# Two-layer encoder with modulated FFNs, two attentions, pooling and gated merging

A Trainium2 kernel in Tile, and a series of changes to it. Each change is traced through the code, then its result is given.

Each layer runs a feed-forward block, a mixer and a second feed-forward block on 512 tokens of width 1024. Float32 operands are split into a rounded high part and a low remainder, and matmuls accumulate the partial products in the PSUM tags `acc` and `mm`. In `proj_qk`, queries and keys are normalised, transposed by head pair and stored so that two matmuls in `logits` give the high-high, high-low and low-high products of one head. Modulation rows are loaded by DMA, wait in `loaded` and are reduced into `modc` by later dots, while `later` places deferred work by an estimate of TensorE time in `pe[0]`. Dependencies tracked on tiles, slot counts per tag and explicit `issue_after` edges order the engines.

## The inputs

The reference program's inputs, by name, type and shape:

~~~text
x: float32 [1, 512, 1024]
c: float32 [1, 1024]
w_ada: float32 [2, 1024, 9216]
b_ada: float32 [2, 9216]
norm_gain: float32 [2, 3, 1024]
ffn_w_gate: float32 [2, 2, 1024, 2816]
ffn_w_up: float32 [2, 2, 1024, 2816]
ffn_w_down: float32 [2, 2, 2816, 1024]
w_in: float32 [2, 1024, 6664]
qk_gain: float32 [2, 4, 64]
rel_bias: float32 [2, 8, 257]
forget_bias: float32 [2, 8]
w_pool: float32 [2, 4, 128, 128]
pool_scale: float32 [2, 512]
w_branch: float32 [2, 3, 512, 1024]
w_out: float32 [2, 1024, 1024]
~~~

## The kernel

This version passes the check below. Parts that the changes do not touch are left out, as marked.

~~~python
import contextlib
import numpy as np
import concourse.bass as bass
import concourse.tile as tile
from concourse import mybir
from concourse.masks import make_identity
F32 = mybir.dt.float32
F32R = mybir.dt.float32r
I32 = mybir.dt.int32
AF = mybir.ActivationFunctionType
ALU = mybir.AluOpType
AX = mybir.AxisListType
P = 128
T = 512
D = 1024
KD = D // P
FF = 2816
KF = FF // P
L = 2
H = 8
HD = 64
NT = T // P
EPS = 1e-6
NEG = -1e30
BIG = 3.0e38
WINDOWS = (2, 4, 8, 16)
FVOFF = (0, 128, 384, 768)
FVLEN = 1280
def encoder_kernel(tc, xT, c, w_ada, b_ada, gains, w_gate, w_up, w_down, w_qkv, w_f, w_ubg,
# ... lines 30 to 32 left out
    def open_pool(**kw):
        p = tc.tile_pool(**kw)
        pools.append(p)
        return p.__enter__()
# ... lines 37 to 42 left out
    NB, NRAW = 17, 2
    def nm(s):
        uid[0] += 1
        return f"{s}_{uid[0]}"
    def st(shape, dt, tag, bufs):
        return sb.tile(shape, dt, tag=tag, bufs=bufs, name=nm(tag))
    WIDE, ENTRY, NARROW = 0, 8, 16
# ... lines 50 to 66 left out
    def acc(shape=(P, T)):
        return ps.tile(list(shape), F32, tag="acc", bufs=4, name=nm("acc"))
    def mmt(shape=(P, T)):
        return ps.tile(list(shape), F32, tag="mm", bufs=4, name=nm("mm"))
    def blk(tag, dt=F32R):
        bufs = {"xv": 4, "v2": 4, "b": NB}[tag]
        return st([P, 2, T], dt, tag, bufs)
    def t1(cols=T):
        return st([P, cols], F32, "t1", 2)
    def t2(cols=T):
        return st([P, cols], F32, "t2", 3)
    pe = [0.0]
# ... lines 79 to 81 left out
        def __init__(self, due, fn, group=None):
            self.due, self.fn, self.group = due, fn, group
        def run(self):
            fn, self.fn = self.fn, None
            if fn is not None:
                fn()
    def later(delay, fn, group=None):
        t = Task(pe[0] + delay, fn, group)
        tasks.append(t)
        return t
# ... lines 92 to 104 left out
    def triple(o, lh, ll, rh, rl, start, stop):
        poll()
        mm(o, lh, rh, start=start, stop=False)
        mm(o, lh, rl, start=False, stop=False)
        mm(o, ll, rh, start=False, stop=stop)
        pe[0] += 3.0 * max(o.shape[-1], 256) / T
# ... lines 111 to 117 left out
    ident = cp.tile([P, P], F32, name="ident")
    make_identity(nc, ident)
    ones = cp.tile([P, P], F32, name="ones")
    nc.vector.memset(ones, 1.0)
    silc = [st([P, D], F32, "b", NB)]
    sil_dram = dr.tile([1, D], F32, name="sil_dram")
# ... lines 124 to 142 left out
    badac = cp.tile([P, L, 9, KD], F32, name="badac")
    nc.sync.dma_start(badac, b_ada)
    gainc = cp.tile([P, L, 3, KD], F32, name="gainc")
    nc.sync.dma_start(gainc, gains)
    qkgc = cp.tile([P, L, 4], F32, name="qkgc")
    psc = cp.tile([P, L, 4], F32, name="psc")
    fbc = cp.tile([H, L], F32, name="fbc")
    icnt = cp.tile([P, 4, 16], F32, name="icnt")
    qg8 = cp.tile([P, L, 4], F32, name="qg8")
    def late_inputs():
        for tile_, src in ((qkgc, qk_gain), (psc, pool_scale), (fbc, fbias), (icnt, inv_cnt)):
            nc.sync.dma_start(tile_, src)
        nc.sync.dma_start(sil_dram, crow)
        nc.vector.tensor_scalar(qg8, qkgc, HD ** -0.5, None, op0=ALU.mult)
    hhi = cp.tile([P, KD, T], F32R, name="hhi")
    hlo = cp.tile([P, KD, T], F32R, name="hlo")
    x_dram = dr.tile([4, P, 2 * T], F32, name="x_dram")
    fv_dram = [dr.tile([H, FVLEN], F32, name=f"fv_dram{l}") for l in range(L)]
    last = {}
    @contextlib.contextmanager
    def after(what):
        if what in last:
            with tc.issue_after(last[what]):
                yield
        else:
            yield
    modc, apre = badac, gainc
    def mod_step(l, j, d, tag="raw"):
        raw = st([P, D], F32, tag, {"v2": 4, "raw": NRAW, "b": NB, "pta": 1}[tag])
        with after("dma"):
            (nc.gpsimd if hold[0] else nc.sync).dma_start(raw, w_ada[l, j, d])
        return lambda: mod_dot(raw, l, j, d)
# ... lines 175 to 187 left out
    KINDS = (0, 1, 2, 3, 4, 5, 7, 6, 8)
# ... lines 189 to 194 left out
    def mod_pop(behind=1):
        mod_flush(behind)
        if mod_ptr[0] < len(mod_queue):
            loaded.append(mod_step(*mod_queue[mod_ptr[0]], mod_tag[0]))
            mod_ptr[0] += 1
    def mod_due(l, j, count):
        return min(len(mod_queue), (l * 9 + KINDS.index(j)) * 8 + count - 16)
    def mod_flush(behind=0):
        while len(loaded) > behind:
            loaded.pop(0)()
    def mod_need(l, j, count=KD):
        due = mod_due(l, j, count)
        while mod_ptr[0] < due:
            mod_pop(2)
        while mod_ptr[0] - len(loaded) < due:
            loaded.pop(0)()
    MOD_RATE = [1.0]
# ... lines 212 to 216 left out
    def behind(engine):
        if engine in gate:
            with tc.issue_after(gate[engine]):
                yield
        else:
            yield
    def side_work(side=True):
        if hold[0]:
            return
# ... lines 226 to 230 left out
        elif side and in_ffn[0] and mod_tag[0] != "raw":
            mod_credit[0] += MOD_RATE[0]
            while mod_credit[0] >= 1.0:
                mod_credit[0] -= 1.0
                mod_pop()
    def wchunk(src, shape, side=True, spare=None, lo_eng=None, place=WIDE):
        lo_eng = lo_eng or nc.vector
        if not rear[0]:
# ... lines 239 to 269 left out
    def rsqrt(v, n):
        return list(rsqrt_steps(v, n))[-1]
    def xd(d):
        return x_blocks[d // 2][:, d % 2, :]
    HALF = T // 2
    class Norm:
# ... lines 276 to 313 left out
        def back(self, hs, bank):
            self.back_start(hs, bank)
            while self.pieces[hs]:
                self.pieces[hs].pop(0)()
        def back_start(self, hs, bank):
# ... lines 319 to 337 left out
            for d in range(KD):
                later(STEP * d, lambda d=d: self.pieces[hs].pop(0)() if len(self.pieces[hs]) == KD - d else None)
    def split_to(hi, lo, src):
        nc.scalar.copy(hi, src)
        nc.vector.tensor_tensor(lo, src, hi.bitcast(F32), op=ALU.subtract)
    def k_outer(chunk_src, nch, lhs_rhs, before_last=None):
        if before_last is None:
            parts, nheld = [(None, slice(0, T), [acc() for _ in range(4)])], 2
        else:
            parts = [(hs, slice(hs * HALF, (hs + 1) * HALF), [b((P, HALF)) for _ in range(4)])
                     for hs, b in enumerate((mmt, acc))]
            nheld = 3
        def go(part, j, chunks):
            _, cols, accs = part
            for c, hi, lo in chunks:
# ... lines 353 to 372 left out
        for part in parts:
# ... lines 374 to 377 left out
            for j in range(4):
                go(part, j, held[-last_:])
                yield j, part[0], part[2][j]
    def residual_tail(d, hs, acc_j, gate, nxt):
        cols = slice(0, T) if hs is None else slice(hs * HALF, (hs + 1) * HALF)
        x = xd(d)[:, cols]
# ... lines 384 to 391 left out
    STEP = 3
    T_FIRST, T_STEP = 40, 16
    T_FIRST1, T_STEP1 = 8, 7
    FIRST, SECOND = slice(0, HALF), slice(HALF, T)
    def minus(o, a, b):
        nc.vector.tensor_tensor(o, a, b, op=ALU.subtract)
    class Blocks:
        def __init__(self, xa=None, bias=None):
            self.xa, self.bias = xa, bias
            self.full, self.parts = [None] * 4, [None] * 4
            steps = ((self.h, 0), (self.h, 2), (self.t1_t3, 0), (self.split, 0), (self.t2_t4, 0), (self.split, 2))
            self.todo = [lambda fn=fn, i=i + m: fn(i) for m in range(2) for fn, i in steps]
        def schedule(self, start, step):
            count = len(self.todo)
            for i in range(count):
                later(start + step * i, lambda i=i: self.todo.pop(0)() if len(self.todo) == count - i else None)
        def finish(self):
            while self.todo:
                self.todo.pop(0)()
# ... lines 411 to 422 left out
        def t1_t3(self, m):
            b1, b2 = self.full[m], self.full[m + 2]
            minus(b1[:, :, FIRST], b1[:, :, SECOND], b1[:, :, FIRST])
            minus(b1[:, :, SECOND], b2[:, :, SECOND], b1[:, :, SECOND])
        def t2_t4(self, m):
            b1, b2 = self.full[m], self.full[m + 2]
            minus(b2[:, :, SECOND], b2[:, :, SECOND], b1[:, :, FIRST])
            minus(b2[:, :, FIRST], b2[:, :, FIRST], b2[:, :, SECOND])
        def split(self, q):
            self.parts[q] = blk("b"), blk("b")
            split_to(*self.parts[q], self.full[q])
# ... lines 434 to 440 left out
    class Seven:
        def __init__(self, srcs, place, vtag="v2", stag="pta"):
            top, low = srcs
            self.place, self.stag = place, stag
            self.u = st([P, 2, 4, P], F32, "raw", NRAW)
            self.v = st([P, 2, 4, P], F32, vtag, {"v2": 4, "b": NB}[vtag])
            for tile_, parts in ((self.u, (low[:, :4], top[:, :4])), (self.v, (low[:, 4:], top[:, 4:]))):
                side_work()
                for i, part in enumerate(parts):
                    last["dma"] = nc.sync.dma_start(tile_[:, i], part).ins
        def put(self, name, pair, src):
            setattr(self, name, pair)
            act_(lambda: nc.scalar.copy(pair[0], src))
            vec_(lambda: nc.vector.tensor_tensor(pair[1], src, pair[0].bitcast(F32), op=ALU.subtract))
        def s1(self):
            vec_(lambda: nc.vector.tensor_tensor(self.u[:, 0], self.u[:, 0], self.v[:, 0], op=ALU.add))
        def a11(self):
            self.put("a", duo((4, P), "w", self.place), self.u[:, 1])
        def s234(self):
            vec_(lambda: nc.vector.tensor_tensor(self.u[:, 1], self.u[:, 0], self.u[:, 1], op=ALU.subtract))
            self.s34 = st([P, 2, 4, P], F32, self.stag, {"v2": 4, "pta": 1}[self.stag])
            s2 = self.u[:, 1].unsqueeze(1).to_broadcast([P, 2, 4, P])
            vec_(lambda: nc.vector.tensor_tensor(self.s34, self.v, s2, op=ALU.subtract))
        def pair12(self):
            self.put("p12", duo((2, 4, P), "ptb"), self.u)
        def second(self):
            self.put("b", duo((2, 4, P), "w", self.place), self.v)
        def pair34(self):
            self.put("p34", duo((2, 4, P), "ptb"), self.s34)
        def prepare(self, *last):
            for step in (self.s1, self.a11, self.s234, self.pair12) + (last or (self.second, self.pair34)):
                step()
        def left(self, name):
            if name == "A11":
                return [(self.a[0][:, k], self.a[1][:, k]) for k in range(4)]
            pair, i = {"A22": (self.b, 0), "A12": (self.b, 1), "S1": (self.p12, 0), "S2": (self.p12, 1),
                       "S3": (self.p34, 0), "S4": (self.p34, 1)}[name]
            return [(pair[0][:, i, k], pair[1][:, i, k]) for k in range(4)]
    order = {}
    def in_order(engine, fn):
        if engine in order:
            with tc.issue_after(order[engine]):
                order[engine] = fn().ins
        else:
            order[engine] = fn().ins
        return order[engine]
    act_ = lambda fn: in_order("act", fn)
    vec_ = lambda fn: in_order("vec", fn)
    def stretch(pairs, blocks, acts):
        srcs = [s for pair in pairs for s in pair]
        order.clear()
        todo = [Seven(srcs[n], ENTRY if n == 0 else NARROW) for n in range(2)]
        todo[0].prepare()
        tens = lambda o, a, b, op: vec_(lambda: nc.vector.tensor_tensor(o, a, b, op=op))
        snap = lambda o, src: act_(lambda: nc.scalar.copy(o, src))
        def use(up, half, part, silu, product):
            cols = slice(half * HALF, (half + 1) * HALF)
            if up:
                tens(product[:, cols], part, silu[:, cols], ALU.mult)
            else:
                act_(lambda: nc.scalar.activation(silu[:, cols], part, AF.Silu))
        def high(pr):
            a = blk("b")
            acts.append(a)
            snap(a[:, 0, :], pr)
            return a, pr
        def low(a, pr):
            tens(a[:, 1, :], pr, a[:, 0, :].bitcast(F32), ALU.subtract)
        before = None
        for n in range(len(srcs)):
            up = n % 2
            now = todo.pop(0)
            nxt = todo[0] if todo else None
            if n + 2 < len(srcs):
                todo.append(Seven(srcs[n + 2], NARROW))
            x, y, w = [(mmt if up else acc)((P, HALF)) for _ in range(3)]
            c = st([P, 3, HALF], F32, "v2", 4)
            if not up:
                silu = [t1(T), t1(T)]
            product = [t2(T), t2(T)] if up else [None, None]
            go = lambda o, left, right, start: add_product(o, now.left(left), blocks.operand(right), start)
            go(x, "A11", "B11", True)
            split = []
            if before:
                use(*before[0])
                use(*before[1])
                if not up:
                    split = [high(before[2][0])]
            snap(y, x)
            if n == len(srcs) - 1:
                cast_behind.extend([order["act"]] * 2)
            if split:
                split.append(high(before[2][1]))
                for pair in split:
                    low(*pair)
            if nxt:
                nxt.s1()
                nxt.a11()
                nxt.s234()
            go(w, "S1", "T1", True)
            snap(c[:, 2], w)
            go(x, "S2", "T2", False)
            snap(c[:, 0], x)
            if nxt:
                nxt.pair12()
            go(y, "A12", "B21", False)
            if nxt:
                nxt.second()
            go(x, "S3", "T3", False)
            snap(c[:, 1], x)
# ... lines 551 to 561 left out
        for pr in product:
            low(*high(pr))
    def apply(parts, func, **kw):
        o = t1(T)
        n = T // len(parts)
        for i, p in enumerate(parts):
            nc.scalar.activation(o[:, i * n:(i + 1) * n], p, func, **kw)
        return o
    class Ffn:
        def __init__(self, l, s):
            self.l, self.s, self.ms = l, s, 2 * s
            self.norm = self.early = None
        def gate_up(self, which, n, **kw):
            return wchunk((w_gate, w_up)[which][self.l, self.s, n], (KD, P), **kw)
        def prefetch(self, xtag):
            mod_need(self.l, 3 * self.ms + 1)
            self.norm = Norm(self.l, self.ms, xtag)
        def prefetch_weights(self):
            mod_need(self.l, 3 * self.ms)
            self.pre = [self.gate_up(0, 0, spare="ptb"), self.gate_up(1, 0, spare="ptb"), self.gate_up(0, 1, spare="b")]
        def unit(self, o, w, cols=slice(0, T), ks=range(KD)):
            for k in ks:
                triple(o[:, cols], w[0][:, k, :], w[1][:, k, :], hhi[:, k, cols], hlo[:, k, cols],
                       k == 0, k == KD - 1)
        def act(self, n, pg, pu, sg=None):
            if sg is None:
                sg = apply([pg], AF.Silu)
            pr = t2(T)
            parts = pu if isinstance(pu, list) else [pu]
            m = T // len(parts)
            for i, p in enumerate(parts):
                cols = slice(i * m, (i + 1) * m)
                nc.vector.tensor_tensor(pr[:, cols], p, sg[:, cols], op=ALU.mult)
            a = blk("b")
            split_to(a[:, 0, :], a[:, 1, :], pr)
            return a
        def run(self, nxt):
            l, s, ms = self.l, self.s, self.ms
            in_ffn[0] = True
            mod_tag[0] = "v2"
            parts = ((0, 6), (6, 8), (14, 8))
            for part, (f0, nf) in enumerate(parts):
                rear[0] = False
                acts = []
                n = 0
                if part == 0 and self.norm is None:
                    acts = self.start()
                    n = 3
                    blocks = Blocks()
                elif part == 0:
                    g0, u0, g1 = self.pre
                    pg, pu, pg1 = mmt(), mmt(), mmt()
                    for hs in range(2):
                        self.norm.back(hs, acc if hs else mmt)
                        cols = slice(hs * HALF, (hs + 1) * HALF)
                        if hs == 0:
                            later(FRONT1, lambda: self.norm.front(1, acc))
                            later(BACK1, lambda: self.norm.back(1, acc))
                        for k in range(KD):
                            self.unit(pg, g0, cols, (k,))
                            self.unit(pu, u0, cols, (k,))
                        self.unit(pg1, g1, cols)
                    u1 = self.gate_up(1, 1)
                    acts.append(self.act(0, pg, pu))
                    pu1 = mmt()
                    self.unit(pu1, u1)
                    acts.append(self.act(1, pg1, pu1))
                    n = 2
                    blocks = Blocks(self.norm.xa, modc[:, l, 3 * ms])
                opening = part == 0 and self.norm is None
                if part == 0:
                    blocks.schedule(*((T_FIRST, T_STEP) if opening else (T_FIRST1, T_STEP1)))
                direct = nf if opening else 0 if part else 4
                MOD_RATE[0] = 1.0 if opening else 0.0
                while n < direct:
                    if self.early is not None:
                        (g, u), self.early = self.early, None
                    else:
                        g, u = self.gate_up(0, f0 + n), self.gate_up(1, f0 + n)
                    pg, pu = mmt(), mmt()
                    self.unit(pg, g)
                    self.unit(pu, u)
                    acts.append(self.act(n, pg, pu))
                    n += 1
                if not opening:
                    blocks.finish()
                if n < nf:
                    stretch([[[w[l, s, f0 + m + i] for i in range(2)] for w in (w_gate, w_up)]
                             for m in range(n, nf, 2)], blocks, acts)
                MOD_RATE[0], rear[0] = 2.0, True
                for c0 in (0, T):
                    def src(c):
                        r0 = (f0 + 2 * c) * P
                        return w_down[l, s, r0:r0 + 2 * P, c0:c0 + T].rearrange("(k p) c -> p k c", p=P)
                    def ops(hi, lo, kt, j):
                        return (hi[:, j * P:(j + 1) * P], lo[:, j * P:(j + 1) * P],
                                acts[kt][:, 0, :], acts[kt][:, 1, :])
                    last = part == len(parts) - 1
                    if last and c0 == 0 and nxt is not None:
                        nxt.prefetch("v2")
                        mod_tag[0], MOD_RATE[0] = "b", 2.0
                    split = last and c0 > 0
                    hook = None
                    if split:
                        hook = nxt.prefetch_weights if nxt is not None else (lambda: None)
                    for j, hs, o in k_outer(src, nf // 2, ops, hook):
                        d = c0 // P + j
                        mod_need(l, 3 * ms + 2, c0 // P + 4)
                        residual_tail(d, hs, o, modc[:, l, 3 * ms + 2, d:d + 1], nxt if last else None)
                        if last and nxt is None:
                            cols = slice(0, T) if hs is None else slice(hs * HALF, (hs + 1) * HALF)
                            nc.sync.dma_start(out[:, d, cols], xd(d)[:, cols])
        def start(self):
            l = self.l
            ssum = st([P, T], F32, "ssum", 1)
            tiles = [sq[:, a, :] for sq in squares for a in range(2)]
            fold = nc.vector.tensor_tensor(ssum, tiles[0], tiles[1], op=ALU.add)
            for tile_ in tiles[2:]:
                fold = nc.vector.tensor_tensor(ssum, ssum, tile_, op=ALU.add)
            order.clear()
            order["vec"] = fold.ins
            pv = mmt((P, NT))
            for t in range(NT):
                mm(pv[:, t:t + 1], ssum[:, t * P:(t + 1) * P], ones[:, 0:1], start=True, stop=True)
            rows, chunks, tbs = {}, {}, {}
            def load(d):
                for j in range(2):
                    rows[j, d] = st([P, D], F32, "v2", 4)
                    nc.sync.dma_start(rows[j, d], w_ada[l, j, d])
                raw = st([P, 6, P], F32, "raw", NRAW)
                last["dma"] = nc.sync.dma_start(raw, w_first[d]).ins
                chunks[d] = raw, *duo((6, P))
            def dot(j, d):
                raw = rows.pop((j, d))
                m = modc[:, l, j, d:d + 1]
                vec_(lambda: nc.vector.tensor_tensor_reduce(out=raw, in0=raw, in1=silc[0], scale=1.0,
                                                            scalar=badac[:, l, j, d:d + 1], op0=ALU.mult,
                                                            op1=ALU.add, accum_out=m))
                if j == 1:
                    g = gainc[:, l, 0, d:d + 1]
                    act_(lambda: nc.scalar.activation(apre[:, l, 0, d:d + 1], m, AF.Identity, scale=g, bias=g))
            def cast(d):
                raw, hi, _ = chunks[d]
                act_(lambda: nc.scalar.copy(hi, raw))
            def rest(d, eng):
                raw, hi, lo = chunks[d]
                return eng.tensor_tensor(lo, raw, hi.bitcast(F32), op=ALU.subtract)
            def low(d):
                tb = tbs.pop(d)
                return vec_(lambda: nc.vector.tensor_tensor(hlo[:, d, :], tb, hhi[:, d, :].bitcast(F32),
                                                            op=ALU.subtract))
            load(0)
            dot(0, 0)
            cast(0)
            v = st([P, NT], F32, "nt_v4", 1)
            with tc.issue_after(order["vec"]):
                nc.vector.tensor_scalar(v, pv, 1.0 / D, EPS, op0=ALU.mult, op1=ALU.add)
            r = rsqrt(v, NT)
            dg = st([P, NT, P], F32, "ssum", 1)
            for t in range(NT):
                if t % 2:
                    act_(lambda: nc.scalar.activation(dg[:, t, :], ident, AF.Copy, scale=r[:, t:t + 1]))
                else:
                    vec_(lambda: nc.vector.tensor_scalar(dg[:, t, :], ident, r[:, t:t + 1], None, op0=ALU.mult))
            rb = mmt()
            mm(rb, ones, dg.rearrange("p a b -> p (a b)"), start=True, stop=True)
# ... lines 728 to 736 left out
            def low_products(d):
                _, hi, _ = chunks.pop(d)
                for o, i in units:
                    poll()
                    mm(o, hi[:, i, :], hlo[:, d, :], start=False, stop=d == KD - 1)
                    pe[0] += 1.0
# ... lines 743 to 767 left out
            return [self.act(n, *pgs[n]) for n in range(3)]
    def qkv_chunk(l, col, c, **kw):
        return wchunk(w_qkv[l, 2 * c * P:(2 * c + 2) * P, col * T:(col + 1) * T]
                      .rearrange("(k p) c -> p k c", p=P), (2, T), **kw)
    ahead = []
    def proj(l, col, evac, pre=None, norm=None):
        accs = [acc() for _ in range(NT)]
        def three(t, k, hi, lo):
            tk = slice(t * P, (t + 1) * P)
            triple2(accs[t], hhi[:, k, tk], hlo[:, k, tk], hi, lo, k == 0, k == KD - 1)
        if norm is not None:
            for hs in range(2):
                norm.back(hs, mmt)
                if hs == 0:
                    later(FRONT2, lambda: norm.front(1, mmt))
                    later(BACK2, lambda: norm.back(1, mmt))
                both = (2 * hs, 2 * hs + 1)
                for k in range(6):
                    hi, lo = pre[k // 2]
                    for t in both:
                        three(t, k, hi[:, k % 2, :], lo[:, k % 2, :])
                if hs == 0:
                    rest = qkv_chunk(l, col, 3)
                for t in both:
                    for kk in range(2):
                        three(t, 6 + kk, rest[0][:, kk, :], rest[1][:, kk, :])
                    evac(t, accs[t])
                yield
            return
        else:
            for c in range(2):
                if col == 3 and c == 1:
                    gate["scalar"], gate["vector"] = last["values cast"], last["values"]
                hi, lo = ahead.pop() if ahead else qkv_chunk(l, col, c)
                if col == 3 and c == 1:
                    gate.clear()
                for kk in range(2):
                    for t in range(NT):
                        three(t, 2 * c + kk, hi[:, kk, :], lo[:, kk, :])
                        yield
        held = [(c, *qkv_chunk(l, col, c)) for c in (2, 3)]
        for t in range(NT):
            if col == 2 and t == NT - 1:
                ahead.append(qkv_chunk(l, 3, 0))
            for c, hi, lo in held:
                for kk in range(2):
                    three(t, 2 * c + kk, hi[:, kk, :], lo[:, kk, :])
                    yield
            evac(t, accs[t])
    def triple2(o, lh, ll, rh, rl, start, stop):
        triple(o, lh, ll, rh, rl, start, stop)
    def proj_v(l, col, tag, res):
        vt = [None] * NT
        def evac(t, a):
            b = st([P, H, 2, HD], F32R, tag, 4)
            a3 = a.rearrange("p (h d) -> p h d", h=H)
            for odd in range(2):
                hi, lo = b[:, odd::2, odd, :], b[:, odd::2, 1 - odd, :]
                last["values cast"] = nc.scalar.copy(hi, a3[:, odd::2, :]).ins
                last["values"] = nc.vector.tensor_tensor(lo, a3[:, odd::2, :], hi.bitcast(F32), op=ALU.subtract).ins
            vt[t] = b
        yield from proj(l, col, evac)
        res.extend(vt)
    def proj_qk(l, col, gcol, is_q, res, pre=None, norm=None):
        lows = []
        qs = []
        def evac(t, a):
            if t == 0:
                qs.extend((st([P, NT, T], F32, "ptb", 2), st([P, NT, H], F32, "qss", 1)))
            qn, ss = qs
            nc.scalar.copy(qn[:, t, :], a)
            sq = t2(T)
            nc.scalar.activation(sq, qn[:, t, :], AF.Square)
            nc.vector.tensor_reduce(ss[:, t, :], sq.rearrange("p (h d) -> p h d", h=H), axis=AX.X, op=ALU.add)
        yield from proj(l, col, evac, pre, norm)
        qn, ss = qs
        norm_of = {}
        def first():
            v = st([P, NT * H], F32, "nt_v32", 2)
            nc.vector.tensor_scalar(v, ss.rearrange("p t h -> p (t h)"), 1.0 / HD, EPS, op0=ALU.mult, op1=ALU.add)
            norm_of["steps"] = rsqrt_steps(v, NT * H)
            next(norm_of["steps"])
        def step():
            norm_of["r"] = next(norm_of["steps"])
        def scale(t):
            q3 = qn[:, t, :].rearrange("p (h d) -> p h d", h=H)
            r = norm_of["r"][:, t * H:(t + 1) * H].unsqueeze(2).to_broadcast([P, H, HD])
            nc.vector.tensor_tensor(q3, q3, r, op=ALU.mult)
        def turn(p):
            pt = mmt()
            for t in range(NT):
                nc.tensor.transpose(pt[:, t * P:(t + 1) * P], qn[:, t, p * P:(p + 1) * P], ident)
            pe[0] += 2.2
            b = blk("b")
            if is_q:
                lows.append(blk("b"))
            first, second = slice(0, HD), slice(HD, P)
            for odd, (own, other) in enumerate(((first, second), (second, first))):
                dst = b[:, odd, :]
                gc = gcol[own, :]
                nc.scalar.activation(dst[own, :], pt[own, :], AF.Identity, scale=gc)
                low = dst[other, :]
                if is_q:
                    nc.gpsimd.dma_start(low.bitcast(F32), dst[own, :].bitcast(F32))
                    nc.gpsimd.memset(lows[p][other, odd, :].bitcast(F32), 0.0)
                    low = lows[p][own, odd, :]
                nc.vector.scalar_tensor_tensor(low, pt[own, :], gc, dst[own, :].bitcast(F32),
                                               op0=ALU.mult, op1=ALU.subtract)
            res.append((b, lows[p]) if is_q else b)
        todo = [first, step, step, step] + [lambda t=t: scale(t) for t in range(NT)]
        todo += [lambda p=p: turn(p) for p in range(4)]
        turns.append(todo)
        for n in range(8):
            later(PACE * n, lambda n=n: todo.pop(0)() if len(todo) == 12 - n else None)
        def ready(p):
            if len(todo) >= 4 - p:
                if heads[0] < (Q_GATE if is_q else K_GATE)[p]:
                    later(8, lambda: ready(p))
                else:
                    while len(todo) >= 4 - p:
                        todo.pop(0)()
        for p in range(4):
            later(TURN + (12 if col == 1 else 0) + 12 * p, lambda p=p: ready(p))
    turns = []
    heads = [2 * H]
    TURN = 52
    PACE = 5
    Q_GATE, K_GATE = (2, 3, 4, 5), (6, 7, 8, 9)
    def finish_turns(upto=3):
        for todo in turns:
            while len(todo) >= 4 - upto:
                todo.pop(0)()
    def forget(l):
        raw = st([P, KD, H], F32, "yl", 1)
        nc.sync.dma_start(raw, w_f[l])
        f2 = st([P, KD, 40], F32R, "ssum", 1)
        nc.gpsimd.memset(f2.bitcast(F32), 0.0)
        split_to(f2[:, :, :H], f2[:, :, 32:32 + H], raw)
        pf = mmt()
        for k in range(KD):
            poll()
            mm(pf[:40, :], f2[:, k, :], hhi[:, k, :], start=(k == 0), stop=False)
            mm(pf[:40, :], f2[:, k, :], hlo[:, k, :], start=False, stop=(k == KD - 1))
            pe[0] += 2.0
        z = t1(T)[:H, :]
        nc.scalar.copy(z, pf[32:32 + H, :])
        nc.vector.scalar_tensor_tensor(z, pf[:H, :], fbc[:, l:l + 1], z, op0=ALU.add, op1=ALU.add)
        a = t2(T)[:H, :]
        nc.vector.scalar_tensor_tensor(a, z, -1.0, z, op0=ALU.mult, op1=ALU.min)
        nc.scalar.activation(a, a, AF.Exp)
        nc.vector.tensor_scalar(a, a, 1.0, None, op0=ALU.add)
        nc.scalar.activation(a, a, AF.Ln)
        nc.vector.scalar_tensor_tensor(z, z, 0.0, a, op0=ALU.min, op1=ALU.subtract)
        cum = t2(T)[:H, :]
        nc.vector.tensor_tensor_scan(cum, z, z, 0.0, op0=ALU.add, op1=ALU.bypass)
        fv = st([H, 768], F32, "strip", 2)
        fz = st([H, T], F32, "ssum", 1)
        for i in range(NT):
            n = (i + 1) * P
            o = fv[:, FVOFF[i]:FVOFF[i] + n] if i < 3 else fz
            nc.vector.tensor_scalar(o, cum[:, :n], -1.0, cum[:, i * P:i * P + 1], op0=ALU.mult, op1=ALU.add)
        nc.sync.dma_start(fv_dram[l][:, :768], fv)
        nc.sync.dma_start(fv_dram[l][:, 768:], fz)
        yield
    def causal(dg):
        nc.gpsimd.affine_select(dg, dg, pattern=[[-1, P]], base=0, channel_multiplier=1,
                                compare_op=ALU.is_ge, fill=NEG)
    def strip_a(l, h):
        s = st([P, 768], F32, "strip", 2)
        nc.sync.dma_start(s[:, :T], rel[l, h])
        yield
        nc.gpsimd.memset(s[0:64, T - 64:T], NEG)
        r = [s[:, T - (i + 1) * P:T] for i in range(NT)]
        yield r
# ... lines 942 to 945 left out
        nc.sync.dma_start(s, fv_dram[l][h:h + 1, :768].broadcast_to([P, 768]))
        yield
        r = [s[:, FVOFF[i]:FVOFF[i] + (i + 1) * P] for i in range(3)]
        for i in range(3):
            causal(r[i][:, i * P:(i + 1) * P])
        yield r
        z = st([P, T], F32, "ssum", 1)
        nc.sync.dma_start(z, fv_dram[l][h:h + 1, 768:].broadcast_to([P, T]))
        yield r
        causal(z[:, 3 * P:])
        yield r + [z]
    def attention(qs, ks, vs, strip, ys, filler, budget, group):
        open_pt = {}
        def logits(h, i, strips):
            p, off = divmod(h, 2)
            (q, ql), k = qs[p], ks[p]
            odd = h % 2
            n = (i + 1) * P
            s = mmt()
            mm(s[:, :n], q[:, odd, i * P:(i + 1) * P], k[:, odd, :n], start=True, stop=False)
            mm(s[:, :n], ql[:, odd, i * P:(i + 1) * P], k[:, odd, :n], start=False, stop=True)
            lg = t1(T)[:, :n]
            mx = st([P, 1], F32, "mx", 4)
            nc.vector.tensor_tensor_reduce(out=lg, in0=s[:, :n], in1=strips[i], scale=-1.0, scalar=BIG,
                                           op0=ALU.add, op1=ALU.min, accum_out=mx)
            pr = t2(T)[:, :n]
            sm = st([P, 1], F32, "sm", 4)
            nc.scalar.activation(pr, lg, AF.Exp, bias=mx, scale=-1.0, accum_out=sm)
            rs = st([P, 1], F32, "rs", 4)
            nc.vector.reciprocal(rs, sm)
            eng = nc.vector if i == NT - 1 else nc.gpsimd
            eng.tensor_scalar(pr, pr, rs, None, op0=ALU.mult)
            pe[0] += 0.5 * (i + 1.5)
            later(LAG_T, lambda: turn(h, i, pr), group)
        def turn(h, i, pr):
            half, c = divmod(i, 2)
            nj = 2 * half + 2
            if c == 0:
                open_pt[h] = st([P, 2, nj, 256], F32R, "ptb" if half else "pta", 2 if half else 1)
            pt = open_pt[h]
            tp = mmt()
            for j in range(i + 1):
                nc.tensor.transpose(tp[:, j * P:(j + 1) * P], pr[:, j * P:(j + 1) * P], ident)
            tv = tp[:, :(i + 1) * P].rearrange("p (j q) -> p j q", q=P)
            dh = pt[:, 0, :i + 1, c * P:(c + 1) * P]
            dl = pt[:, 1, :i + 1, c * P:(c + 1) * P]
            nc.scalar.copy(dh, tv)
            nc.vector.tensor_tensor(dl, tv, dh.bitcast(F32), op=ALU.subtract)
            pe[0] += 0.55 * (i + 1)
            if c == 1:
                later(LAG_V, lambda: weigh(h, half, pt), group)
        def weigh(h, half, pt):
            p, off = divmod(h, 2)
            rows = slice(off * HD, off * HD + HD)
            other = slice(HD - off * HD, 2 * HD - off * HD)
            if off == 0 and half == 0:
                ys.append(blk("b"))
            y = ys[p]
            o = mmt((P, HALF))
            nj = 2 * half + 2
            for j in range(nj):
                q0 = P if j == nj - 1 else 0
                v2 = vs[j][:, h, :, :].rearrange("p a d -> p (a d)")
                mm(o[:, q0:], v2, pt[:, 0, j, q0:], start=(j == 0), stop=False)
                mm(o[:, q0:], v2, pt[:, 1, j, q0:], start=False, stop=(j == nj - 1))
            cols = slice(half * HALF, (half + 1) * HALF)
            yl = st([P, HALF], F32, "yl", 1)
# ... lines 1013 to 1041 left out
    LAG_T, LAG_V = 30, 14
# ... lines 1043 to 1069 left out
    def pool_split(df):
        b = blk("b")
        act_(lambda: nc.scalar.copy(b[:, 0, :], df))
        vec_(lambda: nc.vector.tensor_tensor(b[:, 1, :], df, b[:, 0, :].bitcast(F32), op=ALU.subtract))
        return b
# ... lines 1075 to 1083 left out
    def wpool_load(l):
        raw = st([P, 4, P], F32, "t1", 2)
        nc.sync.dma_start(raw, w_pool[l].rearrange("g c e -> c g e"))
        w = st([P, 2, 4, P], F32R, "pta", 1)
        split_to(w[:, 0], w[:, 1], raw)
        return w[:, 0], w[:, 1]
    def merge_units(l, n, ys, put, tiles=KD):
# ... lines 1091 to 1104 left out
        for d in range(tiles):
# ... lines 1106 to 1119 left out
            put(d, pb, th)
    def merge_pairs(l, jobs, first, blocks):
        gates = lambda n, d: [w_ubg[l, 4 + n * KD + d + i] for i in range(2)]
        tens = lambda o, a, b, op: vec_(lambda: nc.vector.tensor_tensor(o, a, b, op=op))
        snap = lambda o, src: act_(lambda: nc.scalar.copy(o, src))
        todo = [first, Seven(gates(*jobs[1][:2]), ENTRY, stag="v2")]
        for q, (n, d, ys, put, early, middle, late, behind) in enumerate(jobs):
# ... lines 1127 to 1132 left out
            go = lambda o, left, right, start: add_product(o, now.left(left), blocks.operand(right), start)
            def tanh(i, half, part):
                o = th[i][:, half * HALF:(half + 1) * HALF]
                act_(lambda: nc.scalar.activation(o, part, AF.Tanh, scale=0.5))
# ... lines 1137 to 1180 left out
    def drain(*gens):
        for it in gens:
            for _ in it:
                pass
    class Mixer:
        def __init__(self, l):
            self.l = l
        def prefetch(self, xtag):
            mod_need(self.l, 4)
            self.norm = Norm(self.l, 1, xtag)
        def prefetch_weights(self):
            self.pre = [qkv_chunk(self.l, 0, c, spare=t) for c, t in enumerate(("ptb", "ptb", "b"))]
        def run(self, nxt):
# ... lines 1194 to 1209 left out
            def fill_a():
                yield from proj_qk(l, 3, g8[:, 2:3], True, qc)
                yield from proj_qk(l, 4, g[:, 3:4], False, kc)
                yield from proj_v(l, 5, "v2", vc)
            attention(qa, ka, va, lambda h: strip_a(l, h), ya, fill_a(), FILL_A, "a")
            m = []
            def put_a(d, pb, th):
                if d % 2 == 0:
                    m.append(blk("xv", F32))
                nc.vector.scalar_tensor_tensor(m[d // 2][:, d % 2, :], th, 1.0, pb, op0=ALU.add, op1=ALU.mult)
            def put_c(d, pb, th):
                md = m[d // 2][:, d % 2, :]
                tmp = t2(T)
                vec_(lambda: nc.vector.scalar_tensor_tensor(tmp, th, 1.0, pb, op0=ALU.add, op1=ALU.mult))
                vec_(lambda: nc.vector.tensor_tensor(md, md, tmp, op=ALU.add))
            mh, waiting = [], []
            def split_merged():
                md, b = waiting.pop(0)
                act_(lambda: nc.scalar.copy(b[:, 0, :], md))
                vec_(lambda: nc.vector.tensor_tensor(b[:, 1, :], md, b[:, 0, :].bitcast(F32), op=ALU.subtract))
            def put_b(d, pb, th):
                put_c(d, pb, th)
                if waiting:
                    split_merged()
                mh.append(blk("v2" if d in (4, 5) else "b"))
                waiting.append((m[d // 2][:, d % 2, :], mh[-1]))
            ubs = {}
            def fill_c():
                yield from merge_units(l, 0, ya, put_a)
# ... lines 1239 to 1249 left out
            def front(gi):
                return lambda: diffs.update({gi: pool_front(l, gi, us[gi])})
            def cast(gi):
                return lambda: parts.update({gi: pool_split(diffs.pop(gi))})
            def back(gi):
                return lambda: pool_back(l, gi, parts[gi], wp, yb)
# ... lines 1256 to 1269 left out
            jobs = [(2, 2, yc, put_c, [], [], [back(3), back(2)], [front(1)]),
                    (2, 4, yc, put_c, [cast(1)], [], [back(1)], [front(0)]),
                    (2, 6, yc, put_c, [cast(0)], [], [back(0)], [])]
            def rows(dots, *tags):
                def go():
                    mod_flush(len(loaded) - dots)
                    for tag in tags:
                        mod_tag[0] = tag
                        mod_pop(len(loaded))
                return go
            def reload():
                silc[0] = st([P, D], F32, "b", NB)
                nc.sync.dma_start(silc[0], sil_dram.broadcast_to([P, D]))
                rows(0, "pta", "b")()
# ... lines 1284 to 1298 left out
            for c0 in (0, T):
                def src(c):
                    return w_out[l, 2 * c * P:(2 * c + 2) * P, c0:c0 + T].rearrange("(k p) c -> p k c", p=P)
                def ops(hi, lo, kt, j):
                    return (hi[:, j * P:(j + 1) * P], lo[:, j * P:(j + 1) * P], mh[kt][:, 0, :], mh[kt][:, 1, :])
# ... lines 1304 to 1308 left out
    FILL_A, FILL_C = 9.0, 9.0
# ... lines 1310 to 1317 left out
_NAMES = ["xT", "c", "w_ada", "b_ada", "gains", "w_gate", "w_up", "w_down", "w_qkv", "w_f", "w_ubg",
# ... lines 1319 to 1349 left out
def kernel(**inputs):
# ... lines 1351 to 1356 left out
    for name, a in zip(_NAMES, _layout(inputs)):
        arrays[f"in_{name}_dram"] = a
        args.append(nc.dram_tensor(f"in_{name}_dram", a.shape, _mybir.dt.from_np(a.dtype), kind="ExternalInput").ap())
    args.append(nc.dram_tensor("out_0_dram", (P, KD, T), _mybir.dt.from_np(np.dtype("float32")),
# ... lines 1361 to 1367 left out
~~~

## The check

Each version is built for the chip and then run in the instruction-level simulator with its race detector on. The run must end, and the outputs must be finite and agree with the reference within bounds. A version can fail by a data race (a PSUM bank conflict among them), a semaphore race, a deadlock, NaN or inf, wrong values, a read of memory that it has not written, or a refusal by the build. The simulator fills memory that was never written with NaN and refuses most reads of bytes that still belong to an earlier tile. Tile gives a tile its slot at its first write; tiles of one tag take their slots in the order in which the code first writes them, while other ready work may be reordered; a deadlock over slots is found when the kernel is built.

## Change 1, to the kernel above

This one passes the check and is taken as given; some later changes start from it.

~~~diff
--- before.py
+++ after.py
@@ -829,7 +829,6 @@
         yield from proj(l, col, evac)
         res.extend(vt)
     def proj_qk(l, col, gcol, is_q, res, pre=None, norm=None):
-        lows = []
         qs = []
         def evac(t, a):
             if t == 0:
@@ -859,21 +858,19 @@
                 nc.tensor.transpose(pt[:, t * P:(t + 1) * P], qn[:, t, p * P:(p + 1) * P], ident)
             pe[0] += 2.2
             b = blk("b")
+            lo = b[:, 1, :] if is_q else st([P, T], F32R, *(("v2", 4) if col == 1 else ("t2", 3)))
+            nc.scalar.activation(b[:, 0, :], pt, AF.Identity, scale=gcol)
+            nc.vector.scalar_tensor_tensor(lo, pt, gcol, b[:, 0, :].bitcast(F32), op0=ALU.mult, op1=ALU.subtract)
+            first, second = slice(0, HD), slice(HD, P)
             if is_q:
-                lows.append(blk("b"))
-            first, second = slice(0, HD), slice(HD, P)
-            for odd, (own, other) in enumerate(((first, second), (second, first))):
-                dst = b[:, odd, :]
-                gc = gcol[own, :]
-                nc.scalar.activation(dst[own, :], pt[own, :], AF.Identity, scale=gc)
-                low = dst[other, :]
-                if is_q:
-                    nc.gpsimd.dma_start(low.bitcast(F32), dst[own, :].bitcast(F32))
-                    nc.gpsimd.memset(lows[p][other, odd, :].bitcast(F32), 0.0)
-                    low = lows[p][own, odd, :]
-                nc.vector.scalar_tensor_tensor(low, pt[own, :], gc, dst[own, :].bitcast(F32),
-                                               op0=ALU.mult, op1=ALU.subtract)
-            res.append((b, lows[p]) if is_q else b)
+                even = blk("b")
+                moves = ((even[first], b[first]), (even[second], b[first]), (b[first], b[second]))
+                res.append((even, b))
+            else:
+                moves = ((b[second, 1, :], b[second, 0, :]), (b[second, 0, :], lo[first]), (b[first, 1, :], lo[second]))
+                res.append(b)
+            for o, src in moves:
+                nc.gpsimd.dma_start(o.bitcast(F32), src.bitcast(F32))
         todo = [first, step, step, step] + [lambda t=t: scale(t) for t in range(NT)]
         todo += [lambda p=p: turn(p) for p in range(4)]
         turns.append(todo)
@@ -958,12 +955,12 @@
         open_pt = {}
         def logits(h, i, strips):
             p, off = divmod(h, 2)
-            (q, ql), k = qs[p], ks[p]
             odd = h % 2
+            q, k = qs[p][odd], ks[p]
             n = (i + 1) * P
             s = mmt()
-            mm(s[:, :n], q[:, odd, i * P:(i + 1) * P], k[:, odd, :n], start=True, stop=False)
-            mm(s[:, :n], ql[:, odd, i * P:(i + 1) * P], k[:, odd, :n], start=False, stop=True)
+            mm(s[:, :n], q[:, 0, i * P:(i + 1) * P], k[:, odd, :n], start=True, stop=False)
+            mm(s[:, :n], q[:, 1, i * P:(i + 1) * P], k[:, odd, :n], start=False, stop=True)
             lg = t1(T)[:, :n]
             mx = st([P, 1], F32, "mx", 4)
             nc.vector.tensor_tensor_reduce(out=lg, in0=s[:, :n], in1=strips[i], scale=-1.0, scalar=BIG,
~~~

## Change 2, to the kernel above

This one passes the check and is taken as given; a later change starts from it.

~~~diff
--- before.py
+++ after.py
@@ -527,8 +527,6 @@
                 if not up:
                     split = [high(before[2][0])]
             snap(y, x)
-            if n == len(srcs) - 1:
-                cast_behind.extend([order["act"]] * 2)
             if split:
                 split.append(high(before[2][1]))
                 for pair in split:
@@ -577,7 +575,6 @@
             mod_need(self.l, 3 * self.ms + 1)
             self.norm = Norm(self.l, self.ms, xtag)
         def prefetch_weights(self):
-            mod_need(self.l, 3 * self.ms)
             self.pre = [self.gate_up(0, 0, spare="ptb"), self.gate_up(1, 0, spare="ptb"), self.gate_up(0, 1, spare="b")]
         def unit(self, o, w, cols=slice(0, T), ks=range(KD)):
             for k in ks:
@@ -597,11 +594,12 @@
             return a
         def run(self, nxt):
             l, s, ms = self.l, self.s, self.ms
+            if self.norm is not None:
+                mod_need(l, 3 * ms)
             in_ffn[0] = True
             mod_tag[0] = "v2"
             parts = ((0, 6), (6, 8), (14, 8))
             for part, (f0, nf) in enumerate(parts):
-                rear[0] = False
                 acts = []
                 n = 0
                 if part == 0 and self.norm is None:
@@ -648,7 +646,7 @@
                 if n < nf:
                     stretch([[[w[l, s, f0 + m + i] for i in range(2)] for w in (w_gate, w_up)]
                              for m in range(n, nf, 2)], blocks, acts)
-                MOD_RATE[0], rear[0] = 2.0, True
+                MOD_RATE[0] = 1.9
                 for c0 in (0, T):
                     def src(c):
                         r0 = (f0 + 2 * c) * P
@@ -659,7 +657,7 @@
                     last = part == len(parts) - 1
                     if last and c0 == 0 and nxt is not None:
                         nxt.prefetch("v2")
-                        mod_tag[0], MOD_RATE[0] = "b", 2.0
+                        mod_tag[0], MOD_RATE[0] = "pta", 1.0
                     split = last and c0 > 0
                     hook = None
                     if split:
@@ -678,8 +676,7 @@
             fold = nc.vector.tensor_tensor(ssum, tiles[0], tiles[1], op=ALU.add)
             for tile_ in tiles[2:]:
                 fold = nc.vector.tensor_tensor(ssum, ssum, tile_, op=ALU.add)
-            order.clear()
-            order["vec"] = fold.ins
+            gate["vector"] = fold.ins
             pv = mmt((P, NT))
             for t in range(NT):
                 mm(pv[:, t:t + 1], ssum[:, t * P:(t + 1) * P], ones[:, 0:1], start=True, stop=True)
~~~

## Change 3, on top of change 2

~~~diff
--- before.py
+++ after.py
@@ -657,7 +657,7 @@
                     last = part == len(parts) - 1
                     if last and c0 == 0 and nxt is not None:
                         nxt.prefetch("v2")
-                        mod_tag[0], MOD_RATE[0] = "pta", 1.0
+                        mod_tag[0], MOD_RATE[0] = "b", 2.0
                     split = last and c0 > 0
                     hook = None
                     if split:
@@ -676,7 +676,8 @@
             fold = nc.vector.tensor_tensor(ssum, tiles[0], tiles[1], op=ALU.add)
             for tile_ in tiles[2:]:
                 fold = nc.vector.tensor_tensor(ssum, ssum, tile_, op=ALU.add)
-            gate["vector"] = fold.ins
+            order.clear()
+            order["vec"] = fold.ins
             pv = mmt((P, NT))
             for t in range(NT):
                 mm(pv[:, t:t + 1], ssum[:, t * P:(t + 1) * P], ones[:, 0:1], start=True, stop=True)
~~~

The change returns late modulation rows to tag `b` at rate 2.0 and restores `order` in `start`, while `mod_need(l, 3 * ms)` stays in `run`. Two things are to be checked: whether rows in `b` and the weights of `prefetch_weights` all obtain slots without a circular wait, and whether the `modc` column for `3 * ms` is complete before its first reader.

Tag `b` has `NB` = 17 slots. During the last stretch they cover eight tiles from `split` (two for each of four blocks), eight `acts` and `silc[0]`. The rows and the prefetched weights are traced after it. The eight block tiles are freed by products already traced, which wait for no row. That leaves nine used. `mod_pop` keeps at most two rows pending and `mod_need` with `mod_pop(2)` three; the one `spare="b"` chunk, a raw tile, a high and a low part, takes at most three, and the raw tiles of the two `spare="ptb"` chunks take at most two. The sum is 17, which is all of `NB`. The two `spare="ptb"` chunks take the two slots of `ptb` after `p12` and `p34` have been multiplied. Each row leaves through its own dot.

`KINDS` puts 0 before 1, but 7 at place 6 and 6 at place 7. For `ms` = 0 the `mod_need` of `3 * ms + 1` in `prefetch` already covers column 0. For `ms` = 2 it ends with kind 7, and kind 6 is left to the line at the head of `run`. Its second loop runs dots until the due count is met, ahead of the pieces that `self.norm.back` still traces in `run` and of `Blocks(self.norm.xa, modc[:, l, 3 * ms])`, so both read a finished column; the first pieces of half 0, which `later` places from `residual_tail` before `run` begins, rely on rows reduced earlier.

Verdict: it passes the check.

Result: the version passed the check.

## Change 4, to the kernel above

~~~diff
--- before.py
+++ after.py
@@ -859,21 +859,23 @@
                 nc.tensor.transpose(pt[:, t * P:(t + 1) * P], qn[:, t, p * P:(p + 1) * P], ident)
             pe[0] += 2.2
             b = blk("b")
+            first, second = slice(0, HD), slice(HD, P)
             if is_q:
-                lows.append(blk("b"))
-            first, second = slice(0, HD), slice(HD, P)
+                even = blk("b")
+                nc.scalar.activation(b[:, 0, :], pt, AF.Identity, scale=gcol)
+                nc.vector.scalar_tensor_tensor(b[:, 1, :], pt, gcol, b[:, 0, :].bitcast(F32),
+                                               op0=ALU.mult, op1=ALU.subtract)
+                for o, rows, own in ((even, first, first), (even, second, first), (b, first, second)):
+                    nc.gpsimd.dma_start(o[rows].bitcast(F32), b[own].bitcast(F32))
+                res.append((even, b))
+                return
             for odd, (own, other) in enumerate(((first, second), (second, first))):
                 dst = b[:, odd, :]
                 gc = gcol[own, :]
                 nc.scalar.activation(dst[own, :], pt[own, :], AF.Identity, scale=gc)
-                low = dst[other, :]
-                if is_q:
-                    nc.gpsimd.dma_start(low.bitcast(F32), dst[own, :].bitcast(F32))
-                    nc.gpsimd.memset(lows[p][other, odd, :].bitcast(F32), 0.0)
-                    low = lows[p][own, odd, :]
-                nc.vector.scalar_tensor_tensor(low, pt[own, :], gc, dst[own, :].bitcast(F32),
+                nc.vector.scalar_tensor_tensor(dst[other, :], pt[own, :], gc, dst[own, :].bitcast(F32),
                                                op0=ALU.mult, op1=ALU.subtract)
-            res.append((b, lows[p]) if is_q else b)
+            res.append(b)
         todo = [first, step, step, step] + [lambda t=t: scale(t) for t in range(NT)]
         todo += [lambda p=p: turn(p) for p in range(4)]
         turns.append(todo)
~~~

For queries, `turn` now computes high and low parts of both heads in `b`, copies halves by DMA and appends `(even, b)`, while the key path keeps its layout. Two things are to be checked: whether `q[:, odd]` and `ql[:, odd]` in `logits` select the high and low parts of head `h`, and whether `b[first]` is read by both copies into `even` before it is overwritten.

In the query branch the activation writes the high parts of both heads to `b[:, 0, :]`, even head on rows `first`, odd head on `second`; the vector instruction writes the low parts to `b[:, 1, :]`. After the DMAs, `even` holds the even head on both halves and `b` the odd head. In both tiles the middle index is the part: 0 high, 1 low. `logits` still unpacks `(q, ql), k = qs[p], ks[p]`, so `q` is `even` and `ql` is `b`, and it indexes both with `odd`, a head number.

For an even head, `q[:, 0]` is its high part, but `ql[:, 0]` is the odd head's high part. The second matmul adds the odd query times the even key. For an odd head, `q[:, 1]` is the even head's low part and `ql[:, 1]` its own low part, so its high part never enters and its scores nearly vanish.

The copies themselves are sound: both reads of `b[first]` are traced before the DMA that overwrites it, and the tracked dependency orders them. The run ends with finite, wrong attention weights.

Verdict: it gives wrong values.

Result: the version gave wrong values.

~~~text
output 0 (1, 512, 1024): relative error 4.200e-01 (under 2e-2 is asked for); farthest at (0, 445, 558): -17.01410484313965 for 1.0475523471832275
~~~

## Change 5, to the kernel above

~~~diff
--- before.py
+++ after.py
@@ -829,7 +829,6 @@
         yield from proj(l, col, evac)
         res.extend(vt)
     def proj_qk(l, col, gcol, is_q, res, pre=None, norm=None):
-        lows = []
         qs = []
         def evac(t, a):
             if t == 0:
@@ -859,21 +858,28 @@
                 nc.tensor.transpose(pt[:, t * P:(t + 1) * P], qn[:, t, p * P:(p + 1) * P], ident)
             pe[0] += 2.2
             b = blk("b")
-            if is_q:
-                lows.append(blk("b"))
             first, second = slice(0, HD), slice(HD, P)
-            for odd, (own, other) in enumerate(((first, second), (second, first))):
-                dst = b[:, odd, :]
-                gc = gcol[own, :]
-                nc.scalar.activation(dst[own, :], pt[own, :], AF.Identity, scale=gc)
-                low = dst[other, :]
+            if col in (0, 3):
+                both = blk("v2")
+                nc.scalar.activation(both[:, 0, :], pt, AF.Identity, scale=gcol)
+                nc.vector.scalar_tensor_tensor(both[:, 1, :], pt, gcol, both[:, 0, :].bitcast(F32),
+                                               op0=ALU.mult, op1=ALU.subtract)
                 if is_q:
-                    nc.gpsimd.dma_start(low.bitcast(F32), dst[own, :].bitcast(F32))
-                    nc.gpsimd.memset(lows[p][other, odd, :].bitcast(F32), 0.0)
-                    low = lows[p][own, odd, :]
-                nc.vector.scalar_tensor_tensor(low, pt[own, :], gc, dst[own, :].bitcast(F32),
-                                               op0=ALU.mult, op1=ALU.subtract)
-            res.append((b, lows[p]) if is_q else b)
+                    c = blk("b")
+                    moves = [(o[rows], both[own]) for o, own in ((b, first), (c, second)) for rows in (first, second)]
+                else:
+                    moves = [(b[first, 0], both[first, 0]), (b[second, 0], both[first, 1]),
+                             (b[first, 1], both[second, 1]), (b[second, 1], both[second, 0])]
+                for o, part in moves:
+                    nc.gpsimd.dma_start(o.bitcast(F32), part.bitcast(F32))
+            else:
+                for odd, (own, other) in enumerate(((first, second), (second, first))):
+                    dst = b[:, odd, :]
+                    gc = gcol[own, :]
+                    nc.scalar.activation(dst[own, :], pt[own, :], AF.Identity, scale=gc)
+                    nc.vector.scalar_tensor_tensor(dst[other, :], pt[own, :], gc, dst[own, :].bitcast(F32),
+                                                   op0=ALU.mult, op1=ALU.subtract)
+            res.append((b, c) if is_q else b)
         todo = [first, step, step, step] + [lambda t=t: scale(t) for t in range(NT)]
         todo += [lambda p=p: turn(p) for p in range(4)]
         turns.append(todo)
~~~

For columns 0 and 3, `turn` now builds high and low parts of both heads in a `v2` tile `both` and distributes them by DMA into `b` and `c`, which queries return as a pair. Two things are to be checked: whether each `both` obtains a `v2` slot without a circular wait, and whether `(b, c)` has the head and part layout that `logits` indexes.

`both` has a scalar writer, a vector writer and four DMA readers, all inside one `turn`, so nothing traced later holds its slot. Columns 0 and 3 are the queries. The long-lived `vc` tiles of `v2` belong to column 5, the last generator of `fill_a`. Column 3's turns fall due 52 to 88 units after its projection, and its last gate in `Q_GATE` is 5 of 8 heads. The slots close no circle.

For the layout, `moves` copies `both[first]` to both halves of `b` and `both[second]` to both halves of `c`. So `b` is the even head and `c` the odd head, and within each, plane 0 is the high part and plane 1 the low part. `logits` unpacks `(q, ql)` as `(b, c)` and takes plane `odd` of each.

With `odd` = 0 the operands are the even head's high part and the odd head's high part, so a foreign query is multiplied into the even head's key. With `odd` = 1 they are two low parts, the even head's and its own, and the odd head's high part is missing. Every head gets wrong scores.

Verdict: it gives wrong values.

Result: the version gave wrong values.

~~~text
output 0 (1, 512, 1024): relative error 4.200e-01 (under 2e-2 is asked for); farthest at (0, 445, 558): -17.01410484313965 for 1.0475736856460571
~~~

## Change 6, on top of change 1

~~~diff
--- before.py
+++ after.py
@@ -829,6 +829,7 @@
         yield from proj(l, col, evac)
         res.extend(vt)
     def proj_qk(l, col, gcol, is_q, res, pre=None, norm=None):
+        lows = []
         qs = []
         def evac(t, a):
             if t == 0:
@@ -858,7 +859,7 @@
                 nc.tensor.transpose(pt[:, t * P:(t + 1) * P], qn[:, t, p * P:(p + 1) * P], ident)
             pe[0] += 2.2
             b = blk("b")
-            lo = b[:, 1, :] if is_q else st([P, T], F32R, *(("v2", 4) if col == 1 else ("t2", 3)))
+            lo = b[:, 1, :] if is_q else st([P, T], F32R, "v2", 4)
             nc.scalar.activation(b[:, 0, :], pt, AF.Identity, scale=gcol)
             nc.vector.scalar_tensor_tensor(lo, pt, gcol, b[:, 0, :].bitcast(F32), op0=ALU.mult, op1=ALU.subtract)
             first, second = slice(0, HD), slice(HD, P)
@@ -955,12 +956,12 @@
         open_pt = {}
         def logits(h, i, strips):
             p, off = divmod(h, 2)
+            (q, ql), k = qs[p], ks[p]
             odd = h % 2
-            q, k = qs[p][odd], ks[p]
             n = (i + 1) * P
             s = mmt()
-            mm(s[:, :n], q[:, 0, i * P:(i + 1) * P], k[:, odd, :n], start=True, stop=False)
-            mm(s[:, :n], q[:, 1, i * P:(i + 1) * P], k[:, odd, :n], start=False, stop=True)
+            mm(s[:, :n], q[:, odd, i * P:(i + 1) * P], k[:, odd, :n], start=True, stop=False)
+            mm(s[:, :n], ql[:, odd, i * P:(i + 1) * P], k[:, odd, :n], start=False, stop=True)
             lg = t1(T)[:, :n]
             mx = st([P, 1], F32, "mx", 4)
             nc.vector.tensor_tensor_reduce(out=lg, in0=s[:, :n], in1=strips[i], scale=-1.0, scalar=BIG,
~~~

The change restores the `lows` list and the `(q, ql)` indexing by `odd` in `logits`, and puts every key `lo` in `v2`, while `turn` still returns `(even, b)`. Two things are to be checked: whether each `lo` obtains a `v2` slot without a circular wait, and whether `q[:, odd]` and `ql[:, odd]` are the high and low parts of head `h`.

`proj_v(l, 5, "v2", vc)` writes four value tiles into the four slots of `v2`. `weigh` reads `vs[j][:, h, :, :]` for every head, so they stay until head 7 of the attention that takes `vc`. `ready` holds a key `turn` back until `heads[0]` reaches `K_GATE[p]`. The last gate is 9, past the 8 heads whose filler contains column 5, so turn 3 at least follows all four value tiles.

Take the first column 4 turn `p` traced after them. Its `scalar_tensor_tensor` into `lo` needs a `v2` slot, and all four belong to `vc`. Those are freed after heads up to 7, heads `2p` and `2p+1` need `ks[p]`, and `ks[p]` is finished by the two DMAs out of that same `lo`. The circle is closed.

A second fault is the layout. `turn` returns `(even, b)`, with high and low in planes 0 and 1, while `q[:, odd]` and `ql[:, odd]` take the plane as a head number; an even head would mix in the odd head's high part. That would show only in a run, and the slot deadlock stops the build first.

Verdict: it deadlocks.

Result: the version deadlocked.

~~~text
DeadlockException: Deadlock detected!
Tile v2_1098_5956 (needed by I-5958, InstTensorScalarPtr from kernel.py::864) is waiting for a slot of tag 'v2' of pool 'sb' (bufs=4); all of that tag's slots are held by v2_1019_5653, v2_1031_5700, v2_1047_5753, v2_1054_5801.
Tile strip_1444_7331 (needed by I-7332, InstMemset from kernel.py::1056) is waiting for a slot of tag 'strip' of pool 'sb' (bufs=2); all of that tag's slots are held by strip_1297_6711, strip_1340_6874.
Tile ssum_1360_6957 (needed by I-6958, InstDMACopy from kernel.py::951) is waiting for a slot of tag 'ssum' of pool 'sb' (bufs=1); all of that tag's slots are held by ssum_1317_6794.
[cut]
~~~

## Change 7, on top of change 1

~~~diff
--- before.py
+++ after.py
@@ -858,7 +858,7 @@
                 nc.tensor.transpose(pt[:, t * P:(t + 1) * P], qn[:, t, p * P:(p + 1) * P], ident)
             pe[0] += 2.2
             b = blk("b")
-            lo = b[:, 1, :] if is_q else st([P, T], F32R, *(("v2", 4) if col == 1 else ("t2", 3)))
+            lo = b[:, 1, :] if is_q else st([P, T], F32R, "v2", 4)
             nc.scalar.activation(b[:, 0, :], pt, AF.Identity, scale=gcol)
             nc.vector.scalar_tensor_tensor(lo, pt, gcol, b[:, 0, :].bitcast(F32), op0=ALU.mult, op1=ALU.subtract)
             first, second = slice(0, HD), slice(HD, P)
~~~

The change allocates the key low part `lo` under tag `v2` for both key projections, where column 4 previously used `t2`. Two things are to be checked: whether column 4's `lo` tiles can obtain `v2` slots alongside the value tiles of `proj_v(l, 5, "v2", vc)` without a circular wait, and whether each `lo` keeps its bytes until both DMAs from it have read them.

Column 5's `evac` allocates `b` under the tag it is given, `v2`, once for each of `NT` = 4 token tiles, which is all of that tag's slots. These tiles go to `vc`, and `weigh` reads `vs[j][:, h, :, :]` head by head, so none is released before head 7 of the attention that uses them. Column 4's key turns are deferred: `ready` requeues itself while `heads[0] < K_GATE[p]`, with gates 6, 7, 8 and 9. The first attention, whose filler ends with column 5, has only `H` = 8 heads, so turn 3 at least is traced behind the fourth value tile.

At the first such turn `p`, the `scalar_tensor_tensor` that first writes `lo` asks for a `v2` slot and finds zero of four free. A slot comes back only after heads `2p` and `2p+1` have been weighed. Their `logits` read `ks[p]`, and two of its quarters arrive by the DMAs from `lo`. `lo` waits for `vc`, and `vc` waits for `lo`.

The bytes of a `lo` that had a slot would be safe, since both DMA reads are tracked before release.

Verdict: it deadlocks.

Result: the version deadlocked.

~~~text
DeadlockException: Deadlock detected!
Tile v2_1098_5956 (needed by I-5958, InstTensorScalarPtr from kernel.py::863) is waiting for a slot of tag 'v2' of pool 'sb' (bufs=4); all of that tag's slots are held by v2_1019_5653, v2_1031_5700, v2_1047_5753, v2_1054_5801.
Tile strip_1444_7331 (needed by I-7332, InstMemset from kernel.py::1055) is waiting for a slot of tag 'strip' of pool 'sb' (bufs=2); all of that tag's slots are held by strip_1297_6711, strip_1340_6874.
Tile ssum_1360_6957 (needed by I-6958, InstDMACopy from kernel.py::950) is waiting for a slot of tag 'ssum' of pool 'sb' (bufs=1); all of that tag's slots are held by ssum_1317_6794.
[cut]
~~~

## Change 8, to the kernel above

~~~diff
--- before.py
+++ after.py
@@ -958,12 +958,12 @@
         open_pt = {}
         def logits(h, i, strips):
             p, off = divmod(h, 2)
-            (q, ql), k = qs[p], ks[p]
             odd = h % 2
+            q, k = qs[p][odd], ks[p]
             n = (i + 1) * P
             s = mmt()
-            mm(s[:, :n], q[:, odd, i * P:(i + 1) * P], k[:, odd, :n], start=True, stop=False)
-            mm(s[:, :n], ql[:, odd, i * P:(i + 1) * P], k[:, odd, :n], start=False, stop=True)
+            mm(s[:, :n], q[:, 0, i * P:(i + 1) * P], k[:, odd, :n], start=True, stop=False)
+            mm(s[:, :n], q[:, 1, i * P:(i + 1) * P], k[:, odd, :n], start=False, stop=True)
             lg = t1(T)[:, :n]
             mx = st([P, 1], F32, "mx", 4)
             nc.vector.tensor_tensor_reduce(out=lg, in0=s[:, :n], in1=strips[i], scale=-1.0, scalar=BIG,
~~~

In `logits`, the change picks one tile of the query pair by head parity and uses its planes 0 and 1 as the two stationary operands, leaving `proj_qk` as it was. Two things are to be checked: whether `qs[p][odd]` holds the high and low parts of head `h` in those planes, and whether the two products with `k[:, odd, :n]` sum to that head's logits.

`proj_qk` appends `(b, lows[p])`. In both tiles the middle index is the head, through `dst = b[:, odd, :]` and `lows[p][own, odd, :]`. `b[:, odd]` carries that head's high part on its own rows and, by DMA, again on the other rows. `lows[p][:, odd]` carries the low part on its own rows and zero on the others. The tuple position therefore selects the part and the plane selects the head. The new line `q, k = qs[p][odd], ks[p]` reads them the other way round.

For an even head `q` is `b`. Plane 0 is its high part, but plane 1 is the odd head's high part. The second matmul accumulates the odd query against the even key `k[:, 0, :n]` into the same PSUM tile, and the even head's low part is missing. For an odd head `q` is `lows[p]`. Its planes are the even head's low part and its own low part, so no high part of a query is multiplied and the scores are nearly zero.

All operands have been written, so nothing stops the run; the softmax weights are wrong for every head and the output follows them.

Verdict: it gives wrong values.

Result: the version gave wrong values.

~~~text
output 0 (1, 512, 1024): relative error 4.200e-01 (under 2e-2 is asked for); farthest at (0, 445, 558): -17.005699157714844 for 1.0475523471832275
~~~
